# A change to a kernel

A Trainium2 kernel in raw Bass. Each change is traced through the code before it is run; then its result is given, and at the end why.

## The inputs

From the reference program:

~~~python
D_MODEL = 1024
BATCH = 1
SEQ = 256
DEPTH = 2
HG_HEADS = 4
HG_DK = 128
HG_DV = 128
HG_WIDTH = HG_HEADS * HG_DV
HG_CHUNK = 64
DA_HEADS = 4
DA_HEAD_DIM = 64
DA_V_DIM = 2 * DA_HEAD_DIM
DA_WIDTH = DA_HEADS * DA_V_DIM
Q_BLOCK = 128
D_FF = 2816
N_EXPERTS = 8
TOP_K = 2
D_FF_EXPERT = 3584
N_DENSE = (DEPTH + 1) // 2
N_MOE = DEPTH // 2
ADA_CHUNKS = 6
EPS = 1e-6
IN_SIZES = (HG_HEADS * HG_DK, HG_HEADS * HG_DK, HG_WIDTH, HG_WIDTH,
            DA_HEADS * 2 * DA_HEAD_DIM, DA_HEADS * 2 * DA_HEAD_DIM, DA_WIDTH,
            D_MODEL, D_MODEL)
D_IN = sum(IN_SIZES)
MLA_HEADS = 8
MLA_NOPE_DIM = 64
MLA_ROPE_DIM = 32
MLA_V_DIM = 64
MLA_Q_RANK = 384
MLA_KV_RANK = 256
MLA_QK_DIM = MLA_NOPE_DIM + MLA_ROPE_DIM
MOBA_HEADS = 8
MOBA_HEAD_DIM = 64
MOBA_WIDTH = MOBA_HEADS * MOBA_HEAD_DIM
MOBA_BLOCK = 256
MOBA_TOPK = 3
MOBA_Q_CHUNK = 16
CONV_CH = 512
CONV_WIDTH = 31
FFN_CONV_WIDTH = 3
ATTN_Q_BLOCK = 128
ROPE_THETA = 10000.0
NORM_EPS = 1e-6
N_BRANCH = 3
def setup_inputs(seed=0):
    out = dict(first_inputs(seed))
    for name, value in second_inputs(seed + 1).items():
        if name != "x":
            out[name + "_2"] = value
    return out
def setup_inputs(seed=0):
    import zlib
    import numpy as np
    out = dict(_drawn_inputs(seed))
    spreads = {}
    factors = {'hgrn_norm_g': 4.047,
     'da_qnorm_g': 4.707,
     'da_knorm_g': 4.013,
     'da_subln_g': 4.055,
     'b_mod_2': 3.053,
     'mix_norm_g_2': 6.86,
     'mla_q_norm_g_2': 8.0,
     'mla_kv_norm_g_2': 8.0,
     'mla_qn_nope_g_2': 8.0,
     'mla_qn_rope_g_2': 8.0,
     'mla_kn_nope_g_2': 8.0,
     'mla_kn_rope_g_2': 8.0,
     'moba_qn_g_2': 8.0,
     'moba_kn_g_2': 8.0,
     'conv_dw_b_2': 8.0,
     'conv_ln_g_2': 8.0,
     'conv_ln_b_2': 8.0,
     'b_conv_pw2_2': 8.0,
     'ffn_norm_g_2': 3.091,
     'ffn_dw_b_2': 7.153}
    for name, (base, spread) in spreads.items():
        noise = np.random.default_rng([zlib.crc32(name.encode()), seed]).standard_normal(out[name].shape)
        drawn = base * np.exp(spread * noise) if base else spread * noise
        out[name] = __import__('jax').numpy.asarray(drawn.astype(out[name].dtype))
    for name, factor in factors.items():
        out[name] = (out[name] * factor).astype(out[name].dtype)
    return out
~~~

## The kernel

This version passes the check below. Parts that the changes do not touch are left out, as marked.

~~~python
from contextlib import ExitStack
import math
import numpy as np
import concourse.bass as bass
from concourse import mybir
ALU = mybir.AluOpType
ACT = mybir.ActivationFunctionType
F32 = mybir.dt.float32
I32 = mybir.dt.int32
AX = mybir.AxisListType
P = 128
T = 256
# ... lines 13 to 21 left out
EXPERT_CHUNKS = FE_U + DOWN_K
FE_S = FE_U // 2
PAIR_CHUNKS = 2 * EXPERT_CHUNKS
PAIRS = EXPERTS // 2
CONV_W = 31
RING = 4
SLOT = 4096
MODS = 3
EARLY_MODS = 24
ROUND_RING = 6
GBANKS = 3
NEG = -1.0e30
LEVELS = (1, 2, 4, 8, 16, 32, 64)
LAM_INIT = [0.8 - 0.6 * math.exp(-0.3 * l) for l in range(2)]
def column_map():
    at, n = {}, 0
    def put(name, width):
        nonlocal n
        at[name] = (n, width)
        n += width
    put("c1", 8)
    put("quarters", 1)
    put("c2", 8)
    for l in range(2):
        for name, width in (("mix_g", 8), ("ffn_g", 8), ("lb", 4), ("hg_g", 1), ("qn_g", 1), ("kn_g", 1), ("lam", 4),
                            ("sub_g", 1), ("mod_b", 48)):
            put(f"a{l}_{name}", width)
    put("router", 64)
    for l in range(2):
        for name, width in (("mix_g", 8), ("ffn_g", 8), ("mod_b", 48), ("ql_g", 3), ("kl_g", 2), ("qn_g", 1),
                            ("qr_g", 1), ("kn_g", 1), ("kr_g", 1), ("bq_g", 1), ("bk_g", 1), ("dw_w", 4 * CONV_W),
                            ("dw_b", 4), ("ln_g", 4), ("ln_b", 4), ("pw_b", 8), ("fw", 132), ("fb", 44)):
            put(f"b{l}_{name}", width)
    return at, n
def constant_map():
    at, n = {}, 0
    def put(name, width):
        nonlocal n
        at[name] = (n, width)
        n += width
    for name, width in (("ident", 128), ("ones", 256), ("blk64", 128), ("blk32", 128), ("rot64", 128),
                        ("rot32", 128), ("mask", 256), ("levels", 128 * len(LEVELS)), ("alibi", 4 * 256),
                        ("before", 64), ("earlier", 128), ("slots", 128), ("slots64", 128), ("width", 8), ("rank", 8), ("freq64", 1), ("freq32", 1)):
        put(name, width)
    return at, n
def constants():
    at, n = constant_map()
    c = np.zeros((P, n), np.float32)
    p, f = np.arange(P)[:, None], np.arange(P)[None, :]
    def put(name, value):
        o, w = at[name]
        c[:, o:o + w] = value
    put("ident", p == f)
    put("ones", 1.0)
    put("blk64", p // 64 == f // 64)
    put("blk32", p // 32 == f // 32)
    for w in (64, 32):
        h = w // 2
        same = p // w == f // w
        put(f"rot{w}", np.where(same & (p == f + h), -1.0, 0.0) + np.where(same & (p == f - h), 1.0, 0.0))
    dist = (P + p - np.arange(T)[None, :]).astype(np.float32)
    put("mask", np.where(dist < 0, NEG, 0.0))
    put("levels", np.concatenate([(p // (2 * s) == f // (2 * s)) & (p % (2 * s) < s) & (f % (2 * s) >= s)
                                  for s in LEVELS], 1))
    put("alibi", np.concatenate([np.where(dist < 0, NEG, -np.float32(8.0 * 2.0 ** (-8.0 * (h + 1) / 4)) * dist)
                                 for h in range(4)], 1))
    e, j = np.arange(8)[:, None], np.arange(8)[None, :]
    put("earlier", p < f)
    put("slots", np.arange(P, dtype=np.float32)[None, :])
    put("slots64", np.arange(P, dtype=np.float32)[None, :] % 64)
    put("rank", (np.arange(8) // 2 + 4 * (np.arange(8) % 2)).astype(np.float32)[None, :])
    put("width", np.where(np.arange(8) % 2, 64.0, np.where(np.arange(8), 96.0, 128.0)).astype(np.float32)[None, :])
    put("before", (j < e).astype(np.float32).reshape(1, 64))
    for name, w in (("freq64", 64), ("freq32", 32)):
        inv = (1.0 / (np.float32(10000.0) ** (np.arange(0, w, 2, dtype=np.float32) / np.float32(w)))).astype(np.float32)
        put(name, inv[np.arange(P) % (w // 2)][:, None])
    return c
LV = (0,) + LEVELS + (128,)
PHASES = ("n_sq", "n_sum", "n_fin", "n_turn", "n_rope", "h_prep", "h_span", "h_mul", "h_mm", "h_post", "h_out",
          "a_load", "a_soft", "a_weigh", "a_turn", "a_out", "a_copy", "lam_in", "lam_sum", "lam_out", "c_sub", "logits",
# ... lines 102 to 108 stand in the diff
    def chunk(name, idx, width):
        c = dict(id=(name,) + tuple(idx), n=state["chunk"], slot=state["chunk"] % RING, name=name, idx=idx, width=width)
        state["chunk"] += 1
        return c
    def unit(parts, rhs, evac, load, free, mode="F", tile=0, ready=(), after=()):
        u = dict(kind="unit", g=state["bank"], bank=state["bank"] % 2, parts=parts, rhs=rhs, evac=evac,
                 load=load, free=free, mode=mode, tile=tile, ready=ready, after=after)
        state["bank"] += 1
        return u
    def side(kind, **kw):
        s = {"kind": kind, "s": state["side"], "needs": [], **kw}
        state["side"] += 1
        return s
    def fence():
        state["fence"] += 1
        return dict(kind="fence", n=state["fence"])
    def adas(layer, lo, hi):
        out = []
        for a in range(lo, hi):
            out.append(dict(kind="ada", n=state["ada"], layer=layer, a=a))
            state["ada"] += 1
        return out
    def f_units(name, idx, kt, cols, rhs, evacs, ready=()):
        c = chunk(name, idx, kt * cols)
        n = len(evacs)
        return [unit([(c, kt, cols, 256 * j, 0)], rhs, evacs[j], [c] if j == 0 else [], [c] if j == n - 1 else [],
                     ready=ready) for j in range(n)]
    def t_units(c, kt, cols, col, rhs, evacs, load, ready=()):
        return [unit([(c, kt, cols, col, 0)], rhs, evacs[t], load if t == 0 else [], [c] if t == 1 else [], mode="T",
                     tile=t, ready=ready) for t in range(2)]
    def merge(units, sides, lead=0, every=1):
        out, i, n = [], 0, -1
        for u in units:
            out.append(u)
            n += u["kind"] == "unit"
            if u["kind"] == "unit" and n >= lead and (n - lead) % every == 0 and i < len(sides):
                out.append(sides[i])
                i += 1
        return out + sides[i:]
    def spread(items, extra):
        out, i, n = [], 0, 0
        units = sum(it["kind"] == "unit" for it in items)
        for it in items:
            out.append(it)
            if it["kind"] == "unit":
                n += 1
                while i * units < n * len(extra):
                    out.append(extra[i])
                    i += 1
        return out
    def between(items, extra):
        out, i = [], 0
        for n, it in enumerate(items):
            out.append(it)
            while i * len(items) < (n + 1) * len(extra) and i < len(extra):
                out.append(extra[i])
                i += 1
        return out
    def ph(kind, **kw):
        return dict(kind=kind, **kw)
    def small_norm(tag, src, nt, gain, inv, bank, tmp, total=False, mat="ones", const=1.0, post=None, need=(),
                   sum_after=(), y_after=(), col0=0, turn=None, turn_after=(), fin_after=()):
        return dict(tag=tag, src=src, nt=nt, gain=gain, inv=inv, bank=bank, room=tmp[0], sq=tmp[1], y=tmp[2], total=total, mat=mat,
                    const=const, post=post, need=list(need), sum_after=list(sum_after), y_after=list(y_after),
                    col0=col0, turn=turn, turn_after=list(turn_after), fin_after=list(fin_after))
    def lane(tag, what, v, Q, K, scale, bank, last, sm, tmp, need, vneed):
        return dict(tag=tag, what=what, v=v, Q=Q, K=K, scale=scale, bank=bank, last=last, sm=sm, tmp=tmp,
                    need=list(need), vneed=list(vneed), tiles=[(i, q) for i in range(4) for q in range(2)])
    def step(ln, k):
        pe = []
        if 0 <= k - 2 < 8:
            pe.append(ph("a_out", ln=ln, k=k - 2))
        if 0 <= k - 1 < 8:
            pe.append(ph("a_turn", ln=ln, k=k - 1))
        if k < 8:
            pe.append(ph("a_load", ln=ln, k=k))
        return pe
    def fin(ln, k):
        return [ph("a_soft", ln=ln, k=k), ] if k < 8 else []
    def give(ln, k):
        return [ph("a_weigh", ln=ln, k=k), ] if k < 8 else []
    def take(ln, k):
        return [ph("a_copy", ln=ln, k=k - 2)] if 0 <= k - 2 < 8 else []
    def score(units, slots, tail=()):
        out = []
        for i, u in enumerate(units):
            out.append(u)
            out.extend(slots.get(i, []))
        assert all(i < len(units) for i in slots), sorted(slots)
        return out
    def evac(kind, *args):
        return (kind,) + args
    def ff_bank():
        state["ff"] += 1
        return FF_BANKS[(state["ff"] - 1) % len(FF_BANKS)]
    def s_unit(S, parts, rhs, evac, load, free, pair=0):
        u = unit(parts, rhs, evac, load, free, mode="S")
        u.update(bank=(ff_bank(), ff_bank()), S=S, mix=state["mixed"], pair=pair, sums=u["g"] - pair)
        state["mixed"] += 1
        return u
    def h_units(c, kt, rhs, evacs, ready=()):
        return [unit([(c, kt, 512, 0, 0)], rhs, evacs[u], [c] if u == 0 else [], [c] if u == 1 else [], mode="H",
                     tile=u, ready=ready) for u in range(2)]
    def glu_units(S, name, pre, nu, evacs, halves):
        out = h_units(chunk(name, pre + (0,), SLOT), DK, "h", halves)
        for u in out:
            u["bank"] = ff_bank()
        out[1]["half_bank"] = out[0]["bank"]
        for i in range(1, nu):
            c = chunk(name, pre + (i,), SLOT)
            ea, eb = evacs(i)
            parts = [[(c, DK, 512, col, 0)] for col in (0, 256)]
            if i in UP_MIXED:
                pair = [s_unit(S, parts[0], "h", ea, [c], [])]
                pair.append(s_unit(S, parts[1], "h", eb, [], [c], pair=1))
                if i == UP_MIXED[0]:
                    out.insert(-1, ph("t_mix", S=S, rhs="h"))
                out.insert(-1, ph("w_mix", unit=pair[0]))
                out += pair
            else:
                out.append(unit(parts[0], "h", ea, [c], []))
                out[-1]["bank"] = ff_bank()
                out.append(unit(parts[1], "h", eb, [], [c]))
                out[-1]["bank"] = ff_bank()
        return out
    def down_units(S, name, pre, kt, rhs, evacs, before, split):
        out, half = [], kt // 2
        for i in range(4):
            cs = [chunk(name, pre + (i, k), half * 256) for k in range(2)]
            parts = [(cs[0], half, 256, 0, 0), (cs[1], half, 256, 0, half)]
            if i in DOWN_MIXED:
                out.append(s_unit(S, parts, rhs, evacs(i), cs, cs))
            elif i < 3 or not split:
                out.append(unit(parts, rhs, evacs(i), cs, cs))
                out[-1]["bank"] = ff_bank()
            else:
                out += [unit(parts, rhs, evacs(i), cs if u == 0 else [], cs if u == 1 else [], mode="H", tile=u)
                        for u in range(2)]
                for u in out[-2:]:
                    u["bank"] = ff_bank()
        out[0]["kready"] = {kt - 4: ("hid", before - 2), kt - 2: ("hid", before)}
        return out
    def mixes(S, downs, slots):
        for n, i in enumerate(DOWN_MIXED):
            at = slots.setdefault(i - 1 if n else -1, [])
            at[0:0] = [ph("w_mix", unit=downs[i])] if n else [ph("t_mix", S=S, rhs="hid"), ph("w_mix", unit=downs[i])]
    def out_units(name, l, layer, last):
        c = chunk(name, (l, 0), SLOT)
        out = [unit([(c, DK, 512, 256 * j, 0)], "h", evac("resid", layer, 16, 2 * j), [c] if j == 0 else [],
                    [c] if j == 1 else []) for j in range(2)]
        out += h_units(chunk(name, (l, 1), SLOT), DK, "h", [evac("resid", layer, 16, 4)] * 2)
        out[0]["kready"] = {2 * u: ("y", last[u]["g"]) for u in range(4)}
        return out
    def leave(S, whole, split, cut, slots, at, layer, gain, shift, room):
        sq = lambda lo, hi, half, need: ph("x_sq", S=S, lo=lo, hi=hi, half=half, need=need, room=room)
        sums = lambda lo, hi, half: ph("x_sum", S=S, lo=lo, hi=hi, half=half, room=room)
        def rest(half):
            return [ph("x_fin", S=S, half=half, room=room), ph("x_mul", S=S, half=half, room=room, after=[]),
                    ph("x_aff", S=S, half=half, layer=layer, shift=shift)]
        if cut == 6:
            slots.setdefault(0, []).append(ph("tables"))
        early = [("evac", u["g"]) for u in whole]
        slots.setdefault(at, []).extend([ph("acol", S=S, layer=layer, gain=gain, scale=shift + 8),
                                         sq(0, cut, 0, early), sq(0, cut, 1, early)] +
                                        [ph("x_add", S=S, lo=0, hi=cut, half=half, room=room) for half in range(2)])
        slots.setdefault(at + 1, []).extend([sums(0, cut, 0), sums(0, cut, 1),
                                             sq(cut, 8, 0, [("evac", split[0]["g"])]),
                                             ph("x_add", S=S, lo=cut, hi=8, half=0, room=room)])
        split[1]["mid"] = {(12 if cut == 4 else 9): [sums(cut, 8, 0)]}
        read = rest(0)
        read[1]["after"] = [("unit", split[0]["g"])]
        slots[at + 1].extend(read)
        slots.setdefault(at + 2, []).extend([sq(cut, 8, 1, [("evac", split[1]["g"])]),
                                             ph("x_add", S=S, lo=cut, hi=8, half=1, room=room)])
        read = rest(1)
        read[1]["after"] = [("unit", split[1]["g"])]
        slots[at + 2].extend(read)
        return {(12 if cut == 4 else 9): [sums(cut, 8, 1)]}
    def enter(S, units, mid):
        for half in range(2):
            units[half]["kready"] = {k: ("h", S, half, k) for k in range(DK)}
        if mid:
            units[0]["mid"] = mid
    def whole_norm(S, layer, gain, shift, room, need):
        out = [ph("acol", S=S, layer=layer, gain=gain, scale=shift + 8)]
        out += [ph("x_sq", S=S, lo=0, hi=8, half=half, need=need, room=room) for half in range(2)] + [ph("tables")]
        for half in range(2):
            out += [ph("x_sum", S=S, lo=0, hi=8, half=half, room=room), ph("x_fin", S=S, half=half, room=room),
                    ph("x_mul", S=S, half=half, room=room, after=[]),
                    ph("x_aff", S=S, half=half, layer=layer, shift=shift)]
        return out
    plan.append(side("start", needs=[]))
    def first_mod(i):
        return dict(kind="first_mod", i=i, load=[chunk("first_mods", (i,), SLOT)])
    begin = whole_norm("a0m", 0, "a0_mix_g", 0, "a", [])
    pick = lambda kind: [it for it in begin if it["kind"] == kind]
    plan += [first_mod(0), first_mod(1)] + pick("x_sq") + pick("tables")
    plan += [ph("mod_cols", i=0)] + pick("x_sum") + [ph("mod_cols", i=1)]
    for half in range(2):
        plan += [pick("x_fin")[half], pick("x_mul")[half]]
    plan += [first_mod(2), first_mod(3), ph("mod_cols", i=2), ph("mod_cols", i=3)] + pick("acol") + pick("x_aff")
    mid = None
    for l in range(2):
        pre = f"a{l}"
        w, A = "w_in1", f"a{l}"
        z = h_units(chunk(w, (l, 1), SLOT), DK, "h", [evac("act", "Copy", "z", 0) for u in range(2)])
        enter(f"a{l}m", z, mid)
        dq = f_units(w, (l, 4), DK, 512, "h", [evac("act", "Copy", "dq", u) for u in range(2)])
        dk = f_units(w, (l, 5), DK, 512, "h", [evac("act", "Copy", "dk", u) for u in range(2)])
        q = f_units(w, (l, 0), DK, 512, "h", [evac("act", "Copy", "q", u) for u in range(2)])
        cd = chunk(w, (l, 6), SLOT)
        dv = t_units(cd, DK, 512, 0, "h", [evac("act", "Copy", "dv", u) for u in range(2)], [cd])
        cv = chunk(w, (l, 2), SLOT)
        v = t_units(cv, DK, 512, 0, "h", [evac("act", "Copy", "v", u) for u in range(2)], [cv])
        hg = f_units(w, (l, 3), DK, 512, "h", [evac("act", "Copy", "hg", u) for u in range(2)])
        gates = []
        for i in range(4):
            gates += f_units(w, (l, 7 + i), DK, 512, "h",
                             [evac("act", "Copy", "ga" if i < 2 else "gb", 2 * (i % 2) + u) for u in range(2)])
        gates[-1]["open"] = ("ga", "gb")
        gone = gates[-1]["g"]
        def landed(units):
            return [("evac", u["g"]) for u in units]
        n_z = small_norm(A + "z", "z", 4, f"{pre}_hg_g", 1.0 / 128, 0, ("hb", 0, 2048), post=("mul", "hg"),
# ... lines 333 to 387 left out
        if l == 0:
# ... lines 389 to 394 left out
            downs = down_units("a0f", "f2", (), 22, "hid", lambda i: evac("resid", l, 40, 2 * i), last, True)
# ... lines 396 to 407 left out
    for l in range(2):
# ... lines 409 to 518 left out
        downs = down_units(f"b{l}f", "down", (l,), 22, "hid", lambda i: evac("resid", L, 40, 2 * i), last, l == 0)
# ... lines 520 to 529 left out
    for n, it in enumerate(mixed):
        it["before"] = mixed[n - 2]["g"] if n >= 2 else None
# ... lines 532 to 595 left out
def build(nc, arrays, out, book, ccols, ccons):
# ... lines 597 to 600 left out
    with ExitStack() as ctx:
# ... lines 602 to 615 left out
        work = sb("work", [P, WN])
# ... lines 617 to 628 left out
        for name in ("b", "e", "qt", "kt", "kin"):
# ... lines 630 to 656 left out
        R["hid"] = region(0, 28)
# ... lines 658 to 704 left out
        TOKENS = {("a", "h"): [tiles(hb + 2560 + 512 * i, 4) for i in range(4)],
                  ("b", "h"): [tiles(52 * T + 512 * i, 4) for i in range(4)],
                  ("a", "hid"): [tiles(hb + 2560 + KD * P * i, KD) for i in range(4)],
                  ("b", "hid"): [tiles(28 * T + KD * P * i, KD) for i in range(4)]}
# ... lines 709 to 716 left out
        def quads(it):
            at, u = it["S"][0], it["pair"]
            if it["rhs"] == "hid":
                a = [[ring[:, c["slot"], 0:kt * width].rearrange("p (k n) -> p k n", n=width)[:, :, j * P:(j + 1) * P]
                      for c, kt, width, _, _ in it["parts"]] for j in range(2)]
                return a, DOWN_SUMS[at]
            (c, kt, width, col0, _), = it["parts"]
            wt = ring[:, c["slot"], 0:kt * width].rearrange("p (k n) -> p k n", n=width)
# ... lines 725 to 728 left out
        def wide(it):
            if it["rhs"] == "hid":
# ... lines 731 to 785 left out
        vector_done, rows_loaded = sem("vector_done"), sem("rows_loaded")
# ... lines 787 to 790 left out
        done = {"PE": tensor_done, "ACT": scalar_done, "DVE": vector_done}
# ... lines 792 to 797 left out
        before, after = (plan[:cut[0]], plan[cut[0] + 1:]) if cut else (plan, [])
        block = ctx.enter_context(nc.Block())
        @block.sync
        def _(sp):
# ... lines 802 to 832 left out
            run(before)
# ... lines 834 to 861 left out
        def _(pe):
# ... lines 863 to 878 left out
            def unit(it):
# ... lines 880 to 887 left out
                kready = it.get("kready", {})
# ... lines 889 to 891 left out
                if it["mode"] == "F":
                    for j in range(2):
                        n = 0
                        for c, kt, width, col0, k0 in it["parts"]:
                            pe.wait_ge(slot_loaded[c["slot"]], w.at("loaded", c["n"]))
                            wt = ring[:, c["slot"], 0:kt * width].rearrange("p (k n) -> p k n", n=width)
                            for k in range(kt):
                                if j == 0 and k0 + k in kready:
                                    need(kready[k0 + k])
# ... lines 901 to 903 left out
                elif it["mode"] == "H":
                    half, mid, count = it["tile"], it.get("mid", {}), 0
                    for j in range(it["parts"][0][2] // P):
                        n = 0
                        for c, kt, width, col0, k0 in it["parts"]:
                            pe.wait_ge(slot_loaded[c["slot"]], w.at("loaded", c["n"]))
                            wt = ring[:, c["slot"], 0:kt * width].rearrange("p (k n) -> p k n", n=width)
                            for k in range(kt):
                                for ready in mid.get(count, ()):
                                    x_sum(ready)
                                if j == 0 and k0 + k in kready:
                                    need(kready[k0 + k])
# ... lines 916 to 919 left out
                else:
                    (c, kt, width, col0, k0), = it["parts"]
                    pe.wait_ge(slot_loaded[c["slot"]], w.at("loaded", c["n"]))
                    wt = ring[:, c["slot"], 0:kt * width].rearrange("p (k n) -> p k n", n=width)
                    for k in range(kt):
                        for item in it.get("mid", {}).get(k, ()):
                            (n_sum if item["kind"] == "n_sum" else n_turn)(item["nm"])
                        last = mm(psum[:, it["bank"], :], rhs[:, k, it["tile"] * P:(it["tile"] + 1) * P],
                                  wt[:, k, col0:col0 + 512], start=(k == 0), stop=(k == kt - 1))
# ... lines 929 to 1011 left out
            def h_mm(it):
                i, tag = it["i"], it["tag"]
                n = LV[i]
                k, q = (R["kin"], R["q"]) if n == 0 else (R["kt"], R["qt"])
# ... lines 1016 to 1059 left out
            def a_turn(ln, k):
# ... lines 1061 to 1066 left out
                for c in range(1 if ln["what"] == "diff" else 2):
                    for kt in range(q + 1):
                        last = nc.tensor.transpose(sbank(ln["last"])[:, (2 * c + kt) * P:(2 * c + kt + 1) * P],
                                                   soft_w[:, c, kt * P:(kt + 1) * P], con("ident"))
                last.then_inc(tensor_done, w.step(("a_turn", tag, k)))
            def a_out(ln, k):
# ... lines 1073 to 1079 left out
                for c in range(1 if ln["what"] == "diff" else 2):
                    o = sbank(ln["bank"])[:, T + c * P:T + (c + 1) * P]
                    for kt in range(q + 1):
                        last = mm(o, v[:, kt, i * P:(i + 1) * P], turned[:, (c * 2 + kt) * P:(c * 2 + kt + 1) * P],
                                  start=(kt == 0), stop=(kt == q))
# ... lines 1085 to 1265 left out
            run(before)
# ... lines 1267 to 1283 left out
        def _(act):
# ... lines 1285 to 1302 left out
            def mixed_unit(it):
                e, g = it["evac"], it["g"]
                need(("unit_one", g))
                if it["mix"] >= 2:
                    need(("evac_one", it["before"]))
# ... lines 1308 to 1582 left out
            run(before)
# ... lines 1584 to 1590 left out
                    act.wait_ge(tensor_round, r.all_of("PE"))
# ... lines 1592 to 1594 left out
        def _(dve):
# ... lines 1596 to 1626 left out
            def fir_rest(it):
# ... lines 1628 to 1639 left out
                if kind == "fir_b":
# ... lines 1641 to 1643 left out
                    V.tensor_tensor(R["hid"][:, 2 * i:2 * i + 2, :], R["fir"][:, a:a + 2, :], R["fir"][:, a + 2:a + 4, :],
                                    ALU.mult).then_inc(vector_done, w.step(("fir_used", g + 2), ("fir_used", g + 1), ("hid", g)))
            def mixed_unit(it):
# ... lines 1647 to 1649 left out
                elif e[0] == "glu_b":
                    out = R["hid"][:, 2 * e[1]:2 * e[1] + 2, :]
# ... lines 1652 to 1665 left out
                if e[0] == "glu_b":
# ... lines 1667 to 1669 left out
                    hid = R["hid"][:, 2 * i:2 * i + 2, :]
                    V.tensor_tensor(hid, hid, R["silu"][:, 2 * (i % 2):2 * (i % 2) + 2, :], ALU.mult).then_inc(
                        vector_done, w.step(("hid", g)))
# ... lines 1673 to 1686 left out
            def unit(it):
# ... lines 1688 to 1702 left out
                if kind == "fir_a" or kind == "fir_b":
# ... lines 1704 to 1718 left out
                    if kind == "fir_b":
# ... lines 1720 to 1722 left out
                        V.tensor_tensor(R["hid"][:, 2 * i:2 * i + 2, :], R["fir"][:, a:a + 2, :],
                                           R["fir"][:, a + 2:a + 4, :], ALU.mult).then_inc(vector_done, w.step(("fir_used", g + 2), ("fir_used", g + 1), ("hid", g)))
                    return
                if kind == "fir_h":
# ... lines 1727 to 1740 left out
                    if half:
# ... lines 1742 to 1746 left out
                        V.tensor_tensor(R["hid"][:, 0:2, :], R["fir"][:, 0:2, :], R["fir"][:, 2:4, :],
                                        ALU.mult).then_inc(vector_done, w.step(("fir_used", g + 2), ("fir_used", g + 1), ("hid", g)))
# ... lines 1749 to 1753 left out
                if kind == "glu_h":
                    part = slice(it["tile"] * P, (it["tile"] + 1) * P)
                    dve.wait_ge(scalar_done, w.at("glu_a", g))
                    V.tensor_tensor(R["hid"][:, 0:2, part], hbank(it["bank"])[:, 2:4, :], R["silu"][:, 0:2, part],
                                    ALU.mult).then_inc(vector_done, w.step(("evac", g), ("hid", g)))
                    return
                if kind == "glu_b":
                    i = e[1]
                    dve.wait_ge(scalar_done, w.at("glu_a", g - 1))
                    V.tensor_tensor(R["hid"][:, 2 * i:2 * i + 2, :], ps, R["silu"][:, 2 * (i % 2):2 * (i % 2) + 2, :],
                                       ALU.mult).then_inc(vector_done, w.step(("evac", g), ("hid", g)))
# ... lines 1765 to 1905 left out
            def h_mul(it):
# ... lines 1907 to 1911 left out
                V.tensor_tensor(R["kt"], R["kin"], R["e"], ALU.mult).then_inc(vector_done, w.step(("h_mul", tag, i)))
# ... lines 1913 to 2015 left out
            def router(it):
# ... lines 2017 to 2034 left out
                V.tensor_tensor(equal, equal,
                                con("before").rearrange("p (e j) -> p e j", e=8).unsqueeze(1).to_broadcast([P, 2, 8, 8]),
# ... lines 2037 to 2287 left out
            run(before)
# ... lines 2289 to 2296 left out
                    dve.wait_ge(tensor_round, r.all_of("PE"))
# ... lines 2298 to 2301 left out
        def _(pool):
# ... lines 2303 to 2314 left out
            run(before)
            if after:
                last = max(it["n"] for it in before if it["kind"] == "ada")
# ... lines 2318 to 2320 left out
def lay_out(i):
# ... lines 2322 to 2342 left out
    def halves(w):
        k, n = w.shape
        kt = k // P
        return w.reshape(2, kt // 2, P, 4, 256).transpose(3, 0, 2, 1, 4).reshape(4, 2, P, -1)
# ... lines 2347 to 2426 left out
~~~

## The check

Each version is built for the chip and then run in the instruction-level simulator with its race detector on. The run must end, and the outputs must be finite and agree with the reference within bounds. A version can fail by a data race, a semaphore race, a deadlock, NaN or inf, wrong values, a read of memory that it has not written, or a refusal by the build. The simulator fills memory that was never written with NaN and refuses most reads of bytes that still belong to an earlier tile.

## Change 1, to the kernel above

~~~diff
--- before.py
+++ after.py
@@ -102,7 +102,7 @@
           "rope_tables", "tables", "consts", "mod_cols", "acol", "x_sq", "x_sum", "x_fin", "x_mul", "x_aff", "x_add",
           "n_add", "c_add", "t_mix", "w_mix")
 FF_BANKS = (0, 1, 2, 5, 6, 7)
-UP_MIXED = (2, 4, 6, 8, 10)
+UP_MIXED = ()
 DOWN_MIXED = (1, 2)
 def make_plan():
     plan, state = [], {"chunk": 0, "bank": 0, "side": 0, "ada": 0, "fence": 0, "ff": 0, "mixed": 0}
~~~

### Trace

1. The one hunk sets `UP_MIXED = (2, 4, 6, 8, 10)` to `()`. It reaches `if i in UP_MIXED` and `UP_MIXED[0]` in `glu_units`. It touches the `t_mix`/`w_mix` phases for `rhs="h"`, ten `s_unit` entries per dense FFN, the `ff_bank()` and `state["mixed"]` counters, and the evacuation route of even `i`. `DOWN_MIXED` stays `(1, 2)`.

2. Does the empty tuple raise an index error? `if i == UP_MIXED[0]` stands inside `if i in UP_MIXED`, which is never true, so it is not evaluated. Closed by that nesting.

3. Planning by hand with `nu` = 11, as the old entry 10 and `hid` kt = 22 suggest. The first chunk gives two `h_units`, each with one bank. For i = 1 the else branch already ran: `unit(parts[0], "h", ea, [c], [])`, then `unit(parts[1], "h", eb, [], [c])`. Trips i = 2, 6 and 10 now do the same. Load and free lists match the old pair, `[c], []` and `[], [c]`, so chunk numbers and ring slots (`n % 4`) are unchanged. Each chunk is still loaded once and freed once. `state["bank"]` also advances once per unit in both forms, so every `g` is unchanged.

4. Does bank rotation break? Old draws for the glu part were 2 + 5·2 + 5·4 = 32; now 2 + 20 = 22. Downs still draw 1 + 2 + 2 + 1 or 2. From ff = 0 the H units get banks 0 and 1, i = 1 gets 2 and 5, i = 2 gets 6 and 7, i = 3 gets 0 and 1. A unit's bank is reused six draws later. The split flag already made the down count 6 or 7, so the phase of the counter was never fixed by a constant. The wait that guards bank reuse is in left-out lines; whether it follows the stored `bank` is not visible. Nothing printed ties it to the mixed form.

5. Does a plain even `i` compute the same value? F mode walks `for c, kt, width, col0, k0 in it["parts"]`, with col 0 and then 256, as odd `i` does. DVE `glu_b` writes `R["hid"][:, 2 * i:2 * i + 2, :]` from `ps` and `R["silu"][:, 2 * (i % 2):...]`, after `w.at("glu_a", g - 1)`. For i = 2 this is hid 4:6 with silu 0:2; for i = 10, hid 20:22. All 22 tiles are written, 0:2 by `glu_h`. Operands are the ones used at odd `i`: one PSUM tensor and one SBUF tensor, and the Trainium skill allows VectorE at most one PSUM tensor input.

6. Silu slot 0 was filled at mixed even units and by `glu_h`; now plain `glu_a` fills it. Could ACT overwrite it before DVE's multiply at i - 2? The step `("hid", g)` is published by `glu_h`, plain `glu_b` and mixed `glu_b` alike, so a common token exists. ACT's wait is left out. At odd `i` the same plain code already reuses slot 1 from i - 2, though for slot 0 at i = 2 the predecessor is `glu_h`.

7. The conv FFN: plain `fir_b` steps `("fir_used", g + 2), ("fir_used", g + 1), ("hid", g)`, and `fir_rest` steps exactly the same list. With `g` unchanged, later `fir_used` names still exist.

8. The mixed chain: `it["before"] = mixed[n - 2]["g"] if n >= 2 else None`, and ACT does `if it["mix"] >= 2: need(("evac_one", it["before"]))`. The first two mixed units are now downs 1 and 2 with mix 0 and 1, which skip the wait. The next FFN's downs have mix 2 and 3 and look back at existing S units. No name of a removed unit remains here.

9. Does the down path need the removed `t_mix`? `mixes` emits its own `ph("t_mix", S=S, rhs="hid"), ph("w_mix", unit=downs[i])`, so token sums for `hid` have a writer. Its region shares `hb + 2560` with `("a", "h")`; removing the earlier writer and readers removes hazards there. The `t_mix` waits are left out. A wait on a name that only a removed up S unit published would fail, but none is printed.

10. `score` asserts `i < len(units)`. The glu list shrinks from 22 + 6 to 22 items. Whether any slots index that list beyond 21, or by a position a phase depended on, is in left-out lines.

11. `kready` of downs uses `("hid", before - 2)` and `("hid", before)`. Both are second units of i = 9 and i = 10, and both get `("hid", g)` from plain `glu_b` or `fir_b`. Closed.

12. No fault follows from the printed lines: plain units replace mixed ones with equal `g`, chunks and outputs. The riskiest new access is the plain silu slot 0 write at even `i`; its hand-off token is `w.step(("evac", g), ("hid", g))`, with the consuming wait unseen. Residual risk is a left-out bank or `t_mix` wait tied to the old pattern. The forecast is a pass.

Verdict before the run: it passes the check (chance of passing: 77 in 100).

### Result

The version failed with a data race.

~~~text
RaceCondition: Single-core race (core 0)
READ(work) without proper synchronization with prior op WRITE(work) which is DVE instruction #338, but this READ is only synchronized with DVE instructions through #331.
Prior Instruction I-18106 : DVE TensorTensor wait:S[scalar_done]>=125 out=[dt.float32@work_set+4096:[[23168, 128], [1, 512]]] in=[dt.float32@psum_set+3584:[[4096, 128], [1, 512]], dt.float32@work_set+9216:[[23168, 128], [1, 512]]] op=AluOpType.mult  update:S[vector_done]++1
Current Instruction I-3077 :  PE Matmult out=[dt.float32@psum_set+3072:[[4096, 128], [1, 256]]] in=[dt.float32@work_set+4096:[[23168, 128], [1, 256]], dt.float32@ring_set+13568:[[16384, 128], [1, 128]]] start_tensor_calc=False stop_tensor_calc=False tile_size=(128, 128) tile_position=(0, 0) 
~~~

## Trying a fix

The message sets a DVE multiply, #338, against a PE matmul known to follow DVE only through #331. The multiply reads PSUM 3584 (bank 7) and `work` 9216, and writes 512 columns at `work` 4096. With `hid` likely starting at 0 and T = 256, that is `hid` tiles 16 and 17: plain `glu_b` of i = 8. The matmul writes bank 6 (3072) and reads tile 16: down unit 0 at k = 16. Its `kready` holds only kt - 4 = 18 and kt - 2 = 20. Twenty-two glu draws now put it on bank 6, last used by the first unit of i = 8. Likely its bank wait covers that ACT evacuation, not the second unit's multiply. Under the old `UP_MIXED`, six draws back lay i = 9. The repair here is to name a `hid` wait for tile 16. `down_units` serves both FFN kinds, so every pair from tile 2 gets its own token there, without relying on bank distance.

~~~diff
--- before.py
+++ after.py
@@ -247,5 +247,5 @@
                 for u in out[-2:]:
                     u["bank"] = ff_bank()
-        out[0]["kready"] = {kt - 4: ("hid", before - 2), kt - 2: ("hid", before)}
+        out[0]["kready"] = {kt - 2 - 2 * u: ("hid", before - 2 * u) for u in range(half - 1)}
         return out
     def mixes(S, downs, slots):
~~~

Every pair i = 1 to 10 ends in a plain `glu_b` or `fir_b` that publishes `("hid", g)` at its second unit, and those units lie two apart in `g`. At k = 16 PE now waits for `before - 4`, which is i = 8. The waits name earlier work only, so no cycle arises. Space is unchanged. The remaining risk is a hidden second fault: a left-out wait in the `hid` `t_mix`, in the `fir` route or on silu slot 0 that leaned on the removed mixed units. Chance of passing: 69 in 100.

The patched version passed the check.

The run confirms that the added `kready` entries cure the fault, and no second one shows; the patched version was not run on a chip. Each new wait is a true dependency of the tiles read after it. Only the one for i = 8 is shown to be missing; those for i = 1 to 7 may repeat order already held. Tiles 0 and 1 still have no entry of their own and rest on waits in left-out lines. That the bank wait covers the ACT evacuation was a guess at left-out lines. `UP_MIXED` stays empty, so nothing of the change is given up.

## Why change 1 failed

A consumer needs an ordering with the producer of each tile it reads; a bank-reuse wait gives one only by accident of the draw sequence. After the change no wait before k = 16 covered the multiply of i = 8, as the message shows. Formerly the second unit of i = 10 took draws 30 and 31, reusing 24 and 25, the second half of i = 8. The mixed `glu_b` multiply steps only `("hid", g)`, so a wait for the bank's evacuation need not have covered it. Whether that reuse or a left-out mixed wait protected the tile is not shown. The overview page of the Trainium skill calls unsynchronised access to one memory a real hazard; a chip could read too early.

The trace in hindsight. Step 11 went wrong. It quoted `("hid", before - 2)` and `("hid", before)`, confirmed that both tokens are published, and wrote "Closed", without asking which k each guards and what orders the eighteen tiles before them, i = 0 to 8.

Step 4 had the needed figure, reuse six draws later, but used it only for bank safety. Carried on to draws 16 and 17, it shows the last bank-reuse wait before k = 16 ending at the first unit of i = 8. It counted four draws for each mixed pair, but did not ask what ordering those extra draws had given.

Step 9 counted removed mixed work only as removed hazards; it could also carry ordering. Step 12's pass rested on these closures, and the access it called riskiest, the silu slot 0 write, is not the one in the message. The counts of 32 and 22 draws were right.

To carry over. When units change how many banks they draw, list for the consumer every tile it reads, which explicit wait covers it, and which bank-reuse wait had covered the rest; recount those under the new draw sequence.
